# A change to a kernel

A Trainium2 kernel in Tile. Each change is traced through the code before it is run; then its result is given, and at the end why.

## The inputs

From the reference program:

~~~python
D_MODEL = 1024
BATCH = 1
SEQ = 512
DEPTH = 1
DEC_BATCH = 8
DEC_SEQ = 4
PAST_LEN = 4096
PAGE_SIZE = 128
BR_WIDTH = D_MODEL
N_BRANCH = 4
SSD_HEAD_DIM = 64
SSD_HEADS = BR_WIDTH // SSD_HEAD_DIM
SSD_GROUPS = 2
SSD_STATE = 128
SSD_CONV = 4
SSD_CONV_DIM = BR_WIDTH + 2 * SSD_GROUPS * SSD_STATE
S5_GROUP = 16
S5_GROUPS = BR_WIDTH // S5_GROUP
S5_STATE = 64
ML_HEADS = 4
ML_HEAD_DIM = BR_WIDTH // ML_HEADS
MEM_TOKENS = 256
XA_HEADS = 4
XA_HEAD_DIM = BR_WIDTH // XA_HEADS
CHUNK = 64
EPS = 1e-6
IN_SIZES = (BR_WIDTH, SSD_CONV_DIM, SSD_HEADS, BR_WIDTH, BR_WIDTH, BR_WIDTH, BR_WIDTH, BR_WIDTH,
            ML_HEADS, ML_HEADS, BR_WIDTH, BR_WIDTH, BR_WIDTH, BR_WIDTH, N_BRANCH * D_MODEL)
D_IN = sum(IN_SIZES)
kernel_name = 'hybrid_ssd_s5_mlstm_memxattn_step'
_first_inputs = setup_inputs
_narrow_inputs = setup_inputs
~~~

## The kernel

This version passes the check below. Parts that the changes do not touch are left out, as marked.

~~~python
from contextlib import ExitStack
import concourse.bass as bass
import concourse.tile as tile
from concourse import mybir
from concourse.masks import make_identity
from concourse._compat import with_exitstack
F32 = mybir.dt.float32
F32R = mybir.dt.float32r
AF = mybir.ActivationFunctionType
ALU = mybir.AluOpType
AX = mybir.AxisListType
PSUM = bass.MemoryType.PSUM
MUL, ADD, SUB, MAX, MIN = ALU.mult, ALU.add, ALU.subtract, ALU.max, ALU.min
P = 128
D = 1024
TP = 512
NB = 8
TS = 32
NT = TP + TS
HALF = NT // 2
NK = D // P
EPS = 1e-6
NEG = -1.0e30
GSQ = (0.7978845608028654 * 0.044715) ** 0.5
C_Z_SSD, C_XBC, C_DT, C_U, C_Z_S5 = 0, 1024, 2560, 2576, 3600
# ... lines 26 to 32 stand in the diff
    cst = ctx.enter_context(tc.tile_pool(name="cst", bufs=1))
    wp = ctx.enter_context(tc.tile_pool(name="wp", bufs=2))
    psg = ctx.enter_context(tc.tile_pool(name="psg", bufs=2, space=PSUM))
    pst = ctx.enter_context(tc.tile_pool(name="pst", bufs=4, space=PSUM))
    def ctile(shape, name, dt=F32):
        return cst.tile(shape, dt, name=name, tag=name)
# ... lines 39 to 45 left out
    def copy(eng, out, in_):
        if eng is S:
            S.copy(out, in_)
        else:
            eng.tensor_copy(out, in_)
    def tt(eng, out, a, b, op):
        eng.tensor_tensor(out, a, b, op)
    def stt(out, a, s, b, op0, op1):
        V.scalar_tensor_tensor(out, a, s, b, op0, op1)
    def cmul(e1, e2, outr, outi, ar, ai, br, bi, t1, t2):
        tt(e1, outr, ar, br, MUL)
        tt(e2, t1, ai, bi, MUL)
        tt(e1, outr, outr, t1, SUB)
        tt(e2, outi, ar, bi, MUL)
        tt(e1, t2, ai, br, MUL)
        tt(e2, outi, outi, t2, ADD)
    st0 = ctx.enter_context(ExitStack())
    x0 = st0.enter_context(tc.tile_pool(name="x0", bufs=2, side="right", reuse_waits="tile"))
    xn = []
    nrow = x0.tile([P, D], F32, name="nrow", tag="nrow", bufs=1)
    for c in range(5):
        xt = x0.tile([P if c < 4 else TS, D], F32, name="xt", tag=f"xt{c}", bufs=1)
# ... lines 68 to 94 left out
    def rsqrt_col(out, ss, scale):
        p, n = ss.shape
        G.tensor_scalar(out, ss, scale, EPS, MUL, ADD)
        tt(G, out, out, nhalf[0:p, :].to_broadcast([p, n]), ALU.pow)
    mneg = ctile([P, P], "mneg")
    G.memset(mneg, 0.0)
    G.affine_select(out=mneg, in_=mneg, pattern=[[1, P]], compare_op=ALU.is_ge, fill=NEG, base=0, channel_multiplier=-1)
    mnegs = ctile([TS, NB, 4], "mnegs")
    G.affine_select(out=mnegs, in_=mneg[0:TS, 0:TS].rearrange("p (b t) -> p b t", t=4), pattern=[[-4, NB], [0, 4]],
                    compare_op=ALU.is_ge, fill=NEG, base=0, channel_multiplier=1)
    mnegs = mnegs.rearrange("p b t -> p (b t)")
    bmask = ctile([P, NB, TS], "bmask")
    G.memset(bmask, 1.0)
    G.affine_select(out=bmask, in_=bmask, pattern=[[-4, NB], [1, TS]], compare_op=ALU.is_ge, fill=0.0, base=0,
                    channel_multiplier=0)
    G.affine_select(out=bmask, in_=bmask, pattern=[[4, NB], [-1, TS]], compare_op=ALU.is_ge, fill=0.0, base=3,
                    channel_multiplier=0)
    brow = ctile([96, NB], "brow")
    G.memset(brow, 1.0)
    G.affine_select(out=brow[0:TS], in_=brow[0:TS], pattern=[[-4, NB]], compare_op=ALU.is_ge, fill=0.0, base=0,
                    channel_multiplier=1)
    G.affine_select(out=brow[0:TS], in_=brow[0:TS], pattern=[[4, NB]], compare_op=ALU.is_ge, fill=0.0, base=3,
                    channel_multiplier=-1)
    V.tensor_copy(brow[32:64], brow[0:32])
    V.tensor_copy(brow[64:96], brow[0:32])
    e2 = ctile([112, 16], "e2", F32R)
    e2f = x0.tile([112, 16], F32, name="e2f", tag="e2f", bufs=1)
    tt(V, e2f, ident[0:112, 0:16], ident[0:112, 32:48], ADD)
    tt(V, e2f, e2f, ident[0:112, 64:80], ADD)
    tt(V, e2, e2f, ident[0:112, 96:112], ADD)
    xh = ctile([P, NK, NT], "xh", F32R)
# ... lines 126 to 132 stand in the diff
    def halves(t):
        return t.rearrange("p (a t) -> p a t", a=2)
    def unit(w, op, perm=False, raw=None, cols=HALF, nh=2, apart=False):
        if raw is None:
            raw = load(w)
        hi = wp.tile([P, NK, P], F32R, name="whi", tag="whi")
        lo = wp.tile([P, NK, P], F32R, name="wlo", tag="wlo")
# ... lines 140 to 144 left out
        S.copy(hv, rv)
        tt(V, lv, rv, hv.bitcast(F32), SUB)
        ps = psg.tile([P, 2, 512], F32, name="pu", tag="pu")
        xhi, xlo = op
        for a_ in (range(nh) if apart else (range(0, nh),)):
            for k in range(NK):
                for wt, xt, first in ((hi, xhi, k == 0), (hi, xlo, False), (lo, xhi, False)):
                    last = k == NK - 1 and wt is lo
# ... lines 153 to 155 left out
    def zgate(pool, c0, tag="zz", bufs=None):
        pu = unit(wcols(c0), x2)
        z = pool.tile([P, NT], F32, name="zz", tag=tag, bufs=bufs)
        S.activation(halves(z), pu[:, :, 0:HALF], AF.Tanh, scale=0.5)
        stt(halves(z), halves(z), 1.0, pu[:, :, 0:HALF], ADD, MUL)
        return z
    def put(hv, lv, v, scale):
        S.activation(hv, v, AF.Copy, scale=scale)
# ... lines 164 to 170 stand in the diff
            if i < NK:
                pg = unit(wcols(C_G + k * D + i * P), x2)
                g = ev.tile([P, NT], F32, name="gt", tag="gt")
                S.activation(halves(g), pg[:, :, 0:HALF], AF.Tanh, scale=0.5, bias=colh("b_gate", k * NK + i))
# ... lines 175 to 178 left out
            if i > NK:
                return
            g = gq[i - 1]
            pd = unit(I["w_down"][0, k][:, (i - 1) * P:i * P], o2)
            if first:
                stt(halves(merged[:, i - 1, :]), halves(g), 1.0, pd[:, :, 0:HALF], ADD, MUL)
            else:
                stt(halves(g), halves(g), 1.0, pd[:, :, 0:HALF], ADD, MUL)
                tt(G, merged[:, i - 1, :], merged[:, i - 1, :], g, ADD)
            yield
    def step(gen, n=1):
        for _ in range(n):
            next(gen, None)
    for c in range(5):
        n = P if c < 4 else TS
        sq = x0.tile([P, D], F32, name="sq", tag="sq")
        ss = x0.tile([P, 1], F32, name="ss", tag="ss")
        S.activation(sq[0:n], xn[c], AF.Square, accum_out=ss[0:n])
        r = x0.tile([P, 1], F32, name="r", tag="r")
        rsqrt_col(r[0:n], ss[0:n], 1.0 / D)
        stt(xn[c], xn[c], r[0:n], nrow[0:n], MUL, MUL)
        if c < 4:
            for hb in range(2):
# ... lines 202 to 204 left out
                ks_, cs_ = slice(4 * hb, 4 * hb + 4), slice(c * P, (c + 1) * P)
# ... lines 206 to 221 left out
    for nm, n in (("b_gate", 32), ("mem_norm", 8), ("ssd_conv_w", 48), ("ssd_conv_b", 12),
                  ("ssd_norm", 8), ("s5_glu_b", 8)):
        src = I[nm][0]
        if nm == "ssd_conv_w":
            src = src.rearrange("j (k p) -> (j k) p", p=P)
        else:
            src = src.rearrange("(k p) -> k p", p=P)
        dma(rowA[r0:r0 + n, :], src)
        offs[nm] = r0
        r0 += n
    colA = ctile([P, 116], "colA")
    colH = ctile([P, 116], "colH")
    pb = bank("pb")
# ... lines 235 to 239 left out
    dma(rowB[0:8, :], I["ml_norm"][0].rearrange("h (k p) -> (h k) p", p=P))
    sdr = ctile([40, 2], "sdr")
    dma(sdr[32:40, :], I["ssd_d"][0].rearrange("(k h) -> k h", h=2))
    V.tensor_copy(rowB[32:40, :].rearrange("p (h q) -> p h q", h=2), bc(sdr[32:40, :], 2, 64))
    colB = ctile([P, 40], "colB")
    pb = bank("pb")
    T.transpose(pb[:, 0:40], rowB, ident[0:40, 0:40])
    V.tensor_copy(colB, pb[:, 0:40])
    def col(nm, i):
        o = offs[nm] + i
        return colA[:, o:o + 1]
    def colh(nm, i):
        o = offs[nm] + i
        return colH[:, o:o + 1]
# ... lines 254 to 266 stand in the diff
    mlo = xm.tile([P, NK, 256], F32R, name="mlo", tag="mlo")
    xm0c = ExitStack()
    xm0 = xm0c.enter_context(tc.tile_pool(name="xm0", bufs=1, side="right", reuse_waits="tile"))
    for c in range(2):
        xt = xm0.tile([P, D], F32, name="mt", tag="mt", bufs=2)
        dma(xt, I["mem_prompt"][0, c * P:(c + 1) * P, :])
        sc = xm0.tile([P, 2], F32, name="msc", tag="msc")
        sq = xm0.tile([P, D], F32, name="msq", tag="msq")
        S.activation(sq, xt, AF.Square, accum_out=sc[:, 0:1])
        rsqrt_col(sc[:, 0:1], sc[:, 0:1], 1.0 / D)
        V.tensor_scalar(xt, xt, sc[:, 0:1], None, MUL)
        g0 = offs["mem_norm"]
        for hb in range(2):
# ... lines 280 to 282 left out
            ks_ = slice(4 * hb, 4 * hb + 4)
            cs_ = slice(c * P, (c + 1) * P)
            f = xm0.tile([P, 4, P], F32, name="mf", tag="mf")
            tt(V, f, pb.rearrange("p (a t) -> p a t", a=4), bc(colA[:, g0 + 4 * hb:g0 + 4 * hb + 4], 2, P), MUL)
            S.copy(mh[:, ks_, cs_], f)
            tt(V, mlo[:, ks_, cs_], f, mh[:, ks_, cs_].bitcast(F32), SUB)
# ... lines 289 to 313 stand in the diff
    mflat = merged.rearrange("p k t -> p (k t)")
    moff = [0]
    def mtemp(n):
        moff[0] += n
        assert moff[0] <= NK * NT
# ... lines 319 to 328 left out
    s5_loads = [(sdg, I["s5_d"][0].rearrange("(g c) -> g c", c=16)), (ldv[:, 0:2], I["s5_log_dt"][0].rearrange("(a b) -> a b", b=2))]
    for i, nm in enumerate(("re", "im")):
        s5_loads.append((arow[:, i, :], I["s5_a_" + nm][0].rearrange("(a b) n -> a (b n)", b=2)))
        s5_loads.append((bri[:, i], I["s5_b_" + nm][0].rearrange("(a b) n c -> (b n) a c", b=2)))
    for i, nm in enumerate(("re", "im")):
        for b in range(4):
            for g2 in range(2):
                s5_loads.append((crs[i][:, b, g2, :], I["s5_c_" + nm][0].rearrange("(b a h) c n -> b h a c n", b=4, h=2)[b, g2]))
        for q in range(2):
            s5_loads.append((hrs[:, i, q, :], I["state_s5_" + nm][0].rearrange("b (a h) n -> (b a) (h n)", h=2)[q * P:(q + 1) * P, :]))
    mu = mem_units()
    xk = xmc.enter_context(tc.tile_pool(name="xk", bufs=2, side="right", reuse_waits="tile"))
    pacc = pst.tile([P, 512], F32, name="pacc3", tag="bk")
    for b in range(NB):
        step(mu, 2)
        qm = xk.tile([P, 8, TS], F32, name="qmx", tag="qmx")
        tt(G, qm, qs, bc(bmask[:, b, :], 1, 8), MUL)
        kb = xk.tile([P, 2, D], F32, name="kb", tag="kb")
        dma(kb, I["cache_mem_k"][0, b].rearrange("(c p) h d -> p c (h d)", p=P))
        for dst, src in s5_loads[4 * b:4 * b + 4]:
            dma(dst, src)
        for h in range(4):
            kt_ = xk.tile([P, 2, 256], F32, name="kbt", tag="kbt")
# ... lines 352 to 356 left out
            copy(S if h % 2 else V, kt_.rearrange("p a m -> p (a m)"), pb)
            for dt in range(2):
                T.matmul(pacc[32 * h:32 * h + 32, 0:256], qm[:, 2 * h + dt, :], kt_[:, dt, :],
                         start=b == 0 and dt == 0, stop=b == 7 and dt == 1, tile_position=(0, 32 * h))
    xmc.close()
    xv = xac.enter_context(tc.tile_pool(name="xv", bufs=2, side="right", reuse_waits="tile"))
    xp = xac.enter_context(tc.tile_pool(name="xh", bufs=1, side="right", reuse_waits="tile"))
    sc = xv.tile([P, 2], F32, name="xss", tag="xss")
    V.tensor_reduce(sc[:, 0:1], pacc[:, 0:256], AX.X, MAX)
    V.tensor_scalar(sc[:, 0:1], sc[:, 0:1], -1.0 / 16.0, None, MUL)
    ps_ = xv.tile([P, 256], F32, name="pss", tag="pss", bufs=1)
    S.activation(ps_, pacc[:, 0:256], AF.Exp, scale=1.0 / 16.0, bias=sc[:, 0:1], accum_out=sc[:, 1:2])
    V.reciprocal(sc[:, 1:2], sc[:, 1:2])
    V.tensor_scalar(ps_, ps_, sc[:, 1:2], None, MUL)
    pb = bank("pps")
    for m in range(2):
        T.transpose(pb[:, m * P:(m + 1) * P], ps_[:, m * P:(m + 1) * P], ident)
    pts = xv.tile([P, 2, P], F32, name="pts", tag="pts", bufs=1)
# ... lines 375 to 390 stand in the diff
                    c = 2 * hb + a
                    S.activation(pr_[:, c, :], pb[:, a * 256:(a + 1) * 256], AF.Exp, scale=1.0 / 16.0,
                                 bias=sc[:, c:c + 1], accum_out=sc[:, 4 + c:5 + c])
# ... lines 394 to 409 stand in the diff
                y = zz[:, 0:TP]
                tt(V, y, y, pb, MUL)
                put(oh[:, 2 * h + dt, 0:TP], ol[:, 2 * h + dt, 0:TP], y, 0.5)
    s5c = ExitStack()
# ... lines 414 to 432 left out
    def s5_setup():
# ... lines 434 to 482 left out
        for m in (1, 2, 4):
            mr, mi = bc(pwr[:, m, :], 1, m), bc(pwi[:, m, :], 1, m)
# ... lines 485 to 513 left out
        tt(V, fi, fi, w3, SUB)
# ... lines 515 to 517 left out
        cmul(V, G, bbr, bbi, bc(fr, 2, 16), bc(fi, 2, 16), bri[:, 0], bri[:, 1], b1, b2)
        yield
        for cr, dst in zip(crs, (ctr, cti)):
# ... lines 521 to 523 left out
            S.copy(dst.rearrange("p (b a) c -> p b a c", b=4), pc.rearrange("p (b a c) -> p b a c", b=4, c=16))
        yield
        for ri in range(2):
            ph = bank("ph")
            for q in range(2):
                T.transpose(ph[:, q * P:(q + 1) * P], hrs[:, ri, q, :], ident)
            S.copy(h0[:, ri].rearrange("p b a -> p (b a)"), ph[:, 0:256])
        yield
        pd = bank("pd")
        T.transpose(pd[0:16, 0:64], sdg, ident[0:64, 0:64])
# ... lines 534 to 556 stand in the diff
            vb = xv.tile([P, D], F32, name="vb", tag="vb")
            dma(vb, I["cache_mem_v"][0, b, m * P:(m + 1) * P].rearrange("p h d -> p (h d)"))
            for h in range(4):
# ... lines 560 to 566 stand in the diff
    for dt in range(2):
        T.transpose(pb[:, dt * P:(dt + 1) * P], os2[:, dt * P:(dt + 1) * P], ident)
    yv = xv.tile([P, 8, TS], F32, name="yvx", tag="yvx", bufs=1)
    for dt in range(2):
        tt(V, yv.rearrange("p (h a) t -> p a h t", a=2)[:, dt], pb[:, dt * P:(dt + 1) * P].rearrange("p (h t) -> p h t", h=4),
           zs.rearrange("p (h a) t -> p a h t", a=2)[:, dt], MUL)
    put(oh[:, :, TP:NT], ol[:, :, TP:NT], yv, 0.5)
# ... lines 574 to 576 left out
    s5r = s5c.enter_context(tc.tile_pool(name="s5r", bufs=1, side="right", reuse_waits="tile"))
    def s5_in(f):
        pu = unit(wcols(C_U + f * P), x2, perm=True)
# ... lines 580 to 582 left out
        S.copy(uf[:, :, 8:42], pu[:, 0, 0:272].rearrange("p (k s) -> p s k", s=8))
        S.copy(uf[:, :, 42:72], pu[:, 1, 0:240].rearrange("p (k s) -> p s k", s=8))
        us = pu[:, 1, 240:272].rearrange("p (b t) -> p t b", t=4)
# ... lines 586 to 592 left out
    def s5_mats(f):
        gs = slice(4 * f, 4 * f + 4)
# ... lines 595 to 600 left out
        cmul(V, G, bm[:, 0], bm[:, 1], e4(pwr, 8), e4(pwi, 8), bbrf, bbif, q1[:, :, 0:8, :], q2[:, :, 0:8, :])
        bt = s5r.tile([P, 2, 4, P], F32, name="bt", tag="bt")
# ... lines 603 to 607 left out
        cm = s5r.tile([P, 8, 9, 16], F32, name="cm", tag="cm", bufs=2)
        cmv = cm.rearrange("p (a b) l c -> p a b l c", b=2)
# ... lines 610 to 614 left out
        for g2 in range(2):
            pr = slice(64 * g2, 64 * g2 + 64)
            tt(V, cmv[0:64, :, g2], q1[pr], q2[pr], SUB)
# ... lines 618 to 621 left out
        for g2 in range(2):
            pr = slice(64 * g2, 64 * g2 + 64)
            stt(cmv[64:128, :, g2], q1[pr], -1.0, q2[pr], MUL, SUB)
        bbs = s5r.tile([P, 4, 2, 16], F32, name="bbs", tag="bbs")
        for ri, src in enumerate((bbr, bbi)):
            for g2 in range(2):
                V.tensor_copy(bbs[64 * ri:64 * ri + 64, :, g2, :], src[64 * g2:64 * g2 + 64, gs])
        pk = bank("pk")
        for g2 in range(2):
            for a in range(4):
                T.matmul(pk[32 * a:32 * a + 16, g2 * P:(g2 + 1) * P], bbs[:, a, g2, :],
                         cm[:, 2 * a + g2, 0:8, :].rearrange("p l c -> p (l c)"), start=True, stop=True,
                         tile_position=(0, 32 * a))
        kt = s5r.tile([16, 8, P], F32, name="kt", tag="kt")
        for a in range(4):
            copy(S if a % 2 else V, kt[:, 2 * a:2 * a + 2, :].rearrange("p g x -> p (g x)"), pk[32 * a:32 * a + 16, 0:256])
        dk = s5r.tile([16, 8, 16], F32, name="dk", tag="bbs")
        tt(G, dk, bc(ident[0:16, 0:16], 1, 8), bc(d16[:, 8 * f:8 * f + 8], 2, 16), MUL)
        tt(G, kt[:, :, 0:16], kt[:, :, 0:16], dk, ADD)
        tp = s5r.tile([P, 8, P], F32, name="tp", tag="tp", bufs=2)
        G.memset(tp, 0.0)
# ... lines 643 to 649 stand in the diff
        for g in range(8):
            pr = slice(64 * (g % 2), 64 * (g % 2) + 64)
            for ri in range(2):
                T.matmul(pv[ri][pr, (g // 2) * 72:(g // 2) * 72 + 72], bt[:, ri, g // 2, pr], U[:, g, 8:80],
# ... lines 654 to 658 left out
        t1 = s5r.tile([P, 4, 64], F32, name="t1", tag="t1")
        t2 = s5r.tile([P, 4, 64], F32, name="t2", tag="t2")
        tt(V, gr, E[:, 0], vr, MUL)
        tt(V, t1, E[:, 1], vi, MUL)
        tt(G, gr, gr, t1, ADD)
        tt(V, gi, E[:, 0], vi, MUL)
        tt(V, t2, E[:, 1], vr, MUL)
        tt(G, gi, gi, t2, SUB)
# ... lines 667 to 673 left out
        t1 = s5r.tile([P, 4, 64], F32, name="t1", tag="t1")
        t2 = s5r.tile([P, 4, 64], F32, name="t2", tag="t2")
        t3 = s5r.tile([P, 4, 64], F32, name="t3", tag="t3")
        t4 = s5r.tile([P, 4, 64], F32, name="t4", tag="t4")
        tt(V, t1, E[:, 0], gr, MUL)
        tt(G, t2, E[:, 1], gi, MUL)
        tt(V, t3, E[:, 0], gi, MUL)
        tt(G, t4, E[:, 1], gr, MUL)
        for g2 in range(2):
            pr = slice(64 * g2, 64 * g2 + 64)
            tt(V, hsv[0:64, :, g2, 9:73], t1[pr], t2[pr], SUB)
            tt(V, hsv[64:128, :, g2, 9:73], t3[pr], t4[pr], ADD)
            for ri in range(2):
                V.tensor_copy(hsv[64 * ri:64 * ri + 64, :, g2, 0:8], h0[pr, ri, :, gs].rearrange("p b a -> p a b"))
        V.tensor_copy(hp[:, 8 * f:8 * f + 8], hs_[:, :, 72])
        p4 = (bc(pwr[:, 4, gs], 1, NB), bc(pwi[:, 4, gs], 1, NB))
        t1 = s5r.tile([P, NB, 4], F32, name="s1", tag="t1")
        t2 = s5r.tile([P, NB, 4], F32, name="s2", tag="t2")
        hnr, hni = hn[:, 0, :, gs], hn[:, 1, :, gs]
        cmul(V, V, hnr, hni, *p4, h0[:, 0, :, gs], h0[:, 1, :, gs], t1, t2)
# ... lines 694 to 696 left out
    def s5_y(f, U, cm, tp, hs_):
        yj = s5r.tile([P, 8, 72], F32, name="yj", tag="uf")
        for hb in range(2):
            py = bank("py")
            for g4 in range(4):
                g = 4 * hb + g4
                o = py[:, g4 * 72:(g4 + 1) * 72]
                T.matmul(o, tp[:, g, :], U[:, g, 0:72], start=True, stop=False)
                T.matmul(o, cm[:, g, 1:9, :].rearrange("p l c -> p (l c)"), hs_[:, g, 0:72], start=False, stop=True)
            S.copy(yj[:, 4 * hb:4 * hb + 4, :].rearrange("p g k -> p (g k)"), py[:, 0:288])
# ... lines 707 to 711 left out
    def s5_out(f, yt):
        pn = [bank("pn0"), bank("pn1")]
        T.matmul(pn[0][:, 0:272], permid, yt[:, :, 8:42].rearrange("p j k -> p k j"), start=True, stop=True)
        T.matmul(pn[1][:, 0:240], permid, yt[:, :, 42:72].rearrange("p j k -> p k j"), start=True, stop=True)
# ... lines 716 to 728 stand in the diff
    step(gd)
    for f in range(8):
        bt, cm, tp, E = mt_
        hs_ = s5_scan(f, us_[f], bt, E)
# ... lines 733 to 736 left out
        yt = s5_y(f, us_[f], cm, tp, hs_)
        if f < 6:
            us_.append(s5_in(f + 2))
        step(gd, (1, 2, 2, 2, 2, 1, 2, 2)[f])
    s5_out(7, yt)
    ph = bank("pho")
    T.transpose(ph[0:64, 0:P], hp, ident)
    ho = [s5r.tile([P, 4, P], F32, name="ho", tag=t) for t in ("sc1", "sc2")]
    S.copy(ho[0][0:64, 2, :], ph[0:64, 0:P])
    for ri in range(2):
        dma(O[6 + ri][0, 0], ho[0][0:64, 2, 64 * ri:64 * ri + 64])
# ... lines 748 to 750 left out
        S.copy(ho[ri][:, 0:2, :].rearrange("p q n -> p (q n)"), pq[:, 0:256])
        dma(O[13 + ri][0].rearrange("b (a h) n -> (b a) (h n)", h=2).rearrange("(q p) n -> p q n", p=P), ho[ri][:, 0:2, :])
    s5c.close()
    step(gd, 16)
    mid = ctx.enter_context(tc.tile_pool(name="mid", bufs=1, side="right", reuse_waits="tile"))
# ... lines 756 to 758 left out
    TMm = mtile([P, 4, P], "TMm")
# ... lines 760 to 762 left out
    def glu(gl):
# ... lines 764 to 766 left out
            yield
        for i in range(NK):
            pg = unit(I["s5_glu_w"][0][:, i * P:(i + 1) * P], o2)
# ... lines 770 to 776 stand in the diff
                yield
    with tc.tile_pool(name="sd", bufs=1, side="right", reuse_waits="tile") as sd:
        def dtile(shape, name, dt=F32):
# ... lines 780 to 787 left out
        step(gg, 2)
        raw = wp.tile([P, NK, P], F32, name="raw", tag="raw", bufs=3)
        G.memset(raw, 0.0)
        for d0, c0, n in ((0, C_DT, 16), (32, C_I, 4), (64, C_F, 4)):
            dma(raw[:, :, d0:d0 + n], I["w_in"][0][:, c0:c0 + n].rearrange("(k p) c -> p k c", p=P))
        pu = unit(None, x2, raw=raw)
        bcol = dtile([96, 4], "bcol")
        G.memset(bcol, 0.0)
        dma(bcol[0:16, 0:1], I["ssd_dt_bias"][0].rearrange("(h o) -> h o", o=1))
        dma(bcol[32:36, 0:1], I["b_igate"][0].rearrange("(h o) -> h o", o=1))
        dma(bcol[64:68, 0:1], I["b_fgate"][0].rearrange("(h o) -> h o", o=1))
        dma(bcol[0:16, 2:3], I["ssd_a_log"][0].rearrange("(h o) -> h o", o=1))
# ... lines 800 to 803 left out
        sqa = dtile([P, NT], "sqa")
        xs = dtile([P, 8, TS], "xs")
        zs = dtile([P, 8, TS], "zs")
# ... lines 807 to 810 left out
        sdpc = ExitStack()
# ... lines 812 to 817 left out
        def rows():
            with tc.tile_pool(name="sx", bufs=1, side="left", reuse_waits="tile") as sx:
# ... lines 820 to 973 left out
        def conv(ct):
            pu = unit(wcols(C_XBC + ct * P), x2)
# ... lines 976 to 998 left out
        for g in range(2):
# ... lines 1000 to 1004 left out
            for c in range(4):
                sl = slice(c * P, (c + 1) * P)
# ... lines 1007 to 1012 left out
        for j in range(8):
# ... lines 1014 to 1018 left out
            zz = zgate(sr, C_Z_SSD + j * P)
# ... lines 1020 to 1029 left out
            for h2 in range(2):
# ... lines 1031 to 1033 left out
                for c in range(4):
                    sl = slice(c * P, (c + 1) * P)
                    stt(M[:, h2, sl], pb[:, sl], TM[:, c, 32 + h:33 + h], mneg, SUB, MIN)
# ... lines 1037 to 1039 left out
            for c in range(4):
                sl = slice(c * P, (c + 1) * P)
                for h2 in range(2):
                    T.matmul(py[64 * h2:64 * h2 + 64, sl], xd[:, c, h2, :], M[:, h2, sl], start=True, stop=True)
            Y = sr.tile([P, TP], F32, name="Y", tag="Y", bufs=1)
            stt(Y, x, colB[:, 32 + j:33 + j], py, MUL, ADD)
# ... lines 1046 to 1057 left out
            S.copy(fo, pf[:, 0:P])
            dma(O[5][0, 0, 2 * j:2 * j + 2].rearrange("h q n -> (h q) n"), fo)
            pi = bank("pin")
            for c in range(1, 4):
                sl = slice(c * P, (c + 1) * P)
                T.matmul(pi[:, sl], SS[:, c - 1, :], BC[:, 2 + g, sl], start=True, stop=True)
            pe = bank("pea")
            T.matmul(pe[:, P:TP], head_pair(sr, j)[64:112], AH[64:112, P:TP], start=True, stop=True)
            ea = sr.tile([P, 3 * P], F32, name="ea", tag="ea", bufs=1)
# ... lines 1067 to 1079 stand in the diff
            pb = bank("pco")
            for a in range(4):
                T.transpose(pb[0:27, a * P:(a + 1) * P], cgat[:, q * 4 + a, :], ident)
            cvo = sr.tile([27, 512], F32, name="cvo", tag="M", bufs=1)
            S.copy(cvo, pb[0:27, :])
            dma(O[4][0, 0][:, q * 512:(q + 1) * 512], cvo[0:3, :])
            dma(O[11][0].rearrange("b j c -> (b j) c")[:, q * 512:(q + 1) * 512], cvo[3:27, :])
# ... lines 1087 to 1092 left out
        qs, ks, vs = (mq.tile([P, 8, TS], F32, name=n, tag=n) for n in ("qs", "ks", "vs"))
        def ml_qkv(h, dst):
            for t, keep, c0, sc in zip(dst, (qs, ks, vs), (C_Q, C_K, C_V), (1.0, 1.0 / 16.0, 1.0)):
                for dt in range(2):
                    pu = unit(wcols(c0 + h * 256 + dt * P), x2)
                    S.mul(halves(t[:, dt]), pu[:, :, 0:HALF], sc)
# ... lines 1099 to 1104 left out
        for g in range(2):
# ... lines 1106 to 1110 left out
            S.copy(bstk[0:TS, g, :], bf)
            tt(V, bstk[TS:2 * TS, g, :], bf, bstk[0:TS, g, :].bitcast(F32), SUB)
            S.copy(bstk[2 * TS:96, g, :], bf)
            V.tensor_copy(cbs[:, g, :], pb[0:TS, P:P + TS])
        Ms = sr.tile([TS, 16, TS], F32, name="Ms", tag="Ms", bufs=1)
        pb = bank("pms")
# ... lines 1117 to 1141 left out
        for b in range(NB):
# ... lines 1143 to 1149 left out
            for hb in range(2):
                so = sr.tile([P, 4, P], F32, name="so", tag="so", bufs=4)
                dma(so, I["state_ssd"][0, b, 8 * hb:8 * hb + 8].rearrange("(j h) q n -> (h q) j n", h=2))
# ... lines 1153 to 1156 left out
                S.copy(sT.rearrange("p a n -> p (a n)"), pb)
# ... lines 1158 to 1168 left out
                dma(O[12][0, b, 8 * hb:8 * hb + 8].rearrange("(j h) q n -> (h q) j n", h=2), so)
        py = bank("pys")
# ... lines 1171 to 1176 left out
                a = 2 * (j % 2)
                T.matmul(o, yis[:, a:a + 2, :].rearrange("p h q -> p (h q)"), ident[0:TS, 0:TS], start=True, stop=False)
                for h2 in range(2):
                    T.matmul(o[64 * h2:64 * h2 + 64], xds[:, 2 * j + h2, :], Ms[:, 2 * j + h2, :], start=False, stop=True)
# ... lines 1181 to 1191 stand in the diff
        gd = gate_down(0)
        step(gd, 2)
        pb = bank("pss")
        for c in range(5):
            n = P if c < 4 else TS
            T.matmul(pb[0:n, c:c + 1], sqa[:, c * P:c * P + n], ones[:, 0:1], start=True, stop=True)
# ... lines 1198 to 1201 left out
        rsqrt_col(rc, rc, 0.25 / D)
        pb = bank("prb")
        for c in range(4):
            T.matmul(pb[:, c * P:(c + 1) * P], rc[:, c:c + 1].to_broadcast([P, P]), ident, start=True, stop=True)
        rsc = sr.tile([P, NT], F32, name="rsc", tag="rsc", bufs=1)
        S.mul(rsc[:, 0:TP], pb, 0.5)
        pb = bank("prb")
# ... lines 1209 to 1216 stand in the diff
    os_, zs2 = (ml.tile([P, 8, TS], F32, name=n, tag=n) for n in ("os", "zs2"))
    nfin = ml.tile([P, 8], F32, name="nfin", tag="nfin")
    CE = 258
    with tc.tile_pool(name="mlr", bufs=1, side="right", reuse_waits="tile") as mr:
        for h in range(4):
            qh, kh, vh = qkv
            if h < 3:
                qkv = [(mq if h % 2 else mr).tile([P, 2, NT], F32, name=n, tag=n) for n in ("qh", "kh", "vh")]
# ... lines 1225 to 1229 left out
            W = mr.tile([P, TP], F32, name="W", tag="W")
            for c in range(4):
                sl = slice(c * P, (c + 1) * P)
                stt(W[:, sl], pa[:, sl], TMm[:, c, h:h + 1], mneg, ADD, MIN)
            S.activation(W, W, AF.Exp)
            pq = bank("pqk")
            for c in range(4):
                sl = slice(c * P, (c + 1) * P)
# ... lines 1238 to 1243 stand in the diff
                sl = slice(c * P, (c + 1) * P)
                pb = bank("pkv")
# ... lines 1246 to 1260 stand in the diff
                    p2 = bank("pn2")
                    for dt in range(2):
                        T.matmul(p2[:, 0:257], qh[:, dt, sl], cc[:, dt, 0:257], start=dt == 0, stop=dt == 1)
                    stt(nv, p2[:, 0:257], TMm[:, c, 32 + h:33 + h], nv, MUL, ADD)
# ... lines 1265 to 1271 stand in the diff
                        V.tensor_copy(cn[:, dt, 0:257], p3[:, 0:257])
                cc = cn
            dma(O[8][0, 0, h].rearrange("(a p) e -> p a e", p=P), cc[:, :, 0:256])
            V.tensor_copy(nfin[:, 2 * h:2 * h + 2], cc[:, :, 256])
            step(qg, 6)
            den = mr.tile([P, 4], F32, name="den", tag="den")
            stt(den, num[:, :, 256], -1.0, num[:, :, 256], MUL, MAX)
            tt(V, den, den, TMm[:, :, 96 + h], MAX)
# ... lines 1280 to 1282 left out
            to = mr.tile([P, 2, NT], F32, name="to", tag="to")
            sq = mr.tile([P, TP], F32, name="sqm", tag="sqm")
            for dt in range(2):
                pu = unit(wcols(C_O + h * 256 + dt * P), x2)
                S.activation(halves(to[:, dt]), pu[:, :, 0:HALF], AF.Tanh, scale=0.5)
# ... lines 1288 to 1292 left out
                stt(y, y, 1.0, pb, ADD, MUL)
                if dt == 0:
                    S.activation(sq, y, AF.Square)
                else:
                    s2 = mr.tile([P, TP], F32, name="sq2", tag="W")
                    S.activation(s2, y, AF.Square)
# ... lines 1299 to 1302 left out
            rc = mr.tile([P, 4], F32, name="rcm", tag="rcm")
            V.tensor_copy(rc, pb[:, 0:4])
            rsqrt_col(rc, rc, 0.25 / 256.0)
            pr = bank("prb")
            for c in range(4):
                T.matmul(pr[:, c * P:(c + 1) * P], rc[:, c:c + 1].to_broadcast([P, P]), ident, start=True, stop=True)
            for dt in range(2):
                zz = zgate(mr, C_Z_ML + h * 256 + dt * P)
# ... lines 1311 to 1317 stand in the diff
        k3 = stile([96, D], "k3", F32R)
        v3 = stile([96, 4, CE], "v3", F32R)
        vf = stile([TS, 4, CE], "vf")
        kf = ms.tile([TS, 4, 256], F32, name="kf", tag="km")
        G.memset(vf[:, :, 256:258], 1.0)
        for hb in range(2):
# ... lines 1324 to 1328 left out
            hs = slice(2 * hb, 2 * hb + 2)
# ... lines 1330 to 1333 left out
        S.copy(k3[0:TS], kff)
        S.copy(k3[TS:2 * TS], kff)
        tt(V, k3[2 * TS:96], kff, k3[0:TS].bitcast(F32), SUB)
        S.copy(v3[0:TS], vf)
        S.copy(v3[2 * TS:96], vf)
        tt(V, v3[TS:2 * TS], vf, v3[0:TS].bitcast(F32), SUB)
        pb = bank("pqs")
        for h in range(4):
            for dt in range(2):
                T.matmul(pb[0:TS, h * TS:(h + 1) * TS], ks[:, 2 * h + dt, :], qs[:, 2 * h + dt, :], start=dt == 0, stop=dt == 1)
# ... lines 1344 to 1351 left out
        p1 = bank("pi1")
# ... lines 1353 to 1358 left out
        pb = bank("pnr")
# ... lines 1360 to 1364 left out
        for b in range(NB):
# ... lines 1366 to 1369 left out
            for hb in range(2):
# ... lines 1371 to 1378 left out
                for a in range(4):
                    h = 2 * hb + a // 2
                    pb = bank("pcn")
                    T.matmul(pb[:, 0:CE], km[:, (4 * hb + a) * P:(4 * hb + a + 1) * P], v3[:, h, :], start=True, stop=True)
                    stt(cb[:, a, 0:257], cb[:, a, 0:257], dcm[:, 16 + 4 * b + h:17 + 4 * b + h], pb[:, 0:257], MUL, ADD)
                V.tensor_copy(nnew[:, b, 4 * hb:4 * hb + 4], cb[:, :, 256])
                dma(O[15][0, b, 2 * hb:2 * hb + 2].rearrange("h (a p) e -> p (h a) e", p=P), cb[:, :, 0:256])
        pb = bank("pnn")
# ... lines 1387 to 1391 left out
        dma(O[16][0].rearrange("b h (a p) -> (b h a) p", p=P), nr[:, 0, :])
        dma(O[9][0, 0].rearrange("h (a p) -> (h a) p", p=P), nr[0:8, 1, :])
        stt(nm[:, 0:257], pacc[:, 0:257], smc[:, 1:2], nm[:, 0:257], MUL, ADD)
        sc = stile([P, 4], "sc")
        stt(sc[:, 0:1], nm[:, 256:257], -1.0, nm[:, 256:257], MUL, MAX)
        tt(V, sc[:, 0:1], sc[:, 0:1], smc[:, 3:4], MAX)
        V.reciprocal(sc[:, 0:1], sc[:, 0:1])
# ... lines 1399 to 1404 left out
        V.tensor_scalar(hv, hv, sc[:, 0:1], None, MUL)
        hf = stile([P, 256], "hf")
        stt(hf, po[:, 0:256], 1.0, hv, ADD, MUL)
        S.activation(hv, hf, AF.Square, accum_out=sc[:, 1:2])
        rsqrt_col(sc[:, 1:2], sc[:, 1:2], 0.25 / 256.0)
        V.tensor_scalar(hf, hf, sc[:, 1:2], None, MUL)
        ph = bank("phs")
# ... lines 1412 to 1420 stand in the diff
    mlp.__exit__(None, None, None)
    mqp.__exit__(None, None, None)
# ... lines 1423 to 1429 stand in the diff
        xr, xf = (fo.tile([P, 5, D], F32, name=n, tag=n) for n in ("xr", "xf"))
        for c in range(5):
            dma(xr[:, c, :] if c < 4 else xr[0:TS, c, :],
                I["x_prompt"][0, c * P:(c + 1) * P, :] if c < 4 else I["x_sample"].rearrange("b t d -> (b t) d"))
        ss = fo.tile([P, 5, NK], F32, name="fss", tag="fss")
        G.memset(ss, 1.0)
        for i in range(NK):
            end = i == NK - 1
            cols = slice(i * P, (i + 1) * P)
            pu = unit(I["w_out"][0][:, cols], o2, apart=end)
            o = fo.tile([P, NT], F32, name="of", tag="of", bufs=2)
            for a in range(2):
                copy(S if a else V, o[:, a * HALF:(a + 1) * HALF], pu[:, a, 0:HALF])
            for c0, c1 in ((0, 2), (2, 4), (4, 5)) if end else ((0, 4), (4, 5)):
# ... lines 1444 to 1449 left out
                for c in range(c0, c1):
                    sq = fo.tile([P, P], F32, name="fsq", tag="fsq", bufs=4)
                    S.activation(sq[0:n], xr[0:n, c, cols], AF.Square, accum_out=ss[0:n, c, i:i + 1])
                tt(V if end else G, xf[0:n, c0:c1, cols], v, bc(fg[0:n, cols], 1, c1 - c0), MUL)
        sc = fo.tile([P, 5], F32, name="fsc", tag="fsc")
        for c0, c1 in ((0, 2), (2, 5)):
            V.tensor_reduce(sc[:, c0:c1], ss[:, c0:c1], AX.X, ADD)
            rsqrt_col(sc[:, c0:c1], sc[:, c0:c1], 1.0 / D)
            for c in range(c0, c1):
                n = P if c < 4 else TS
                if c % 2:
                    S.activation(xf[0:n, c], xf[0:n, c], AF.Copy, scale=sc[0:n, c:c + 1])
                else:
                    V.tensor_scalar(xf[0:n, c], xf[0:n, c], sc[0:n, c:c + 1], None, MUL)
                dma(O[0][0, c * P:(c + 1) * P, :] if c < 4 else O[1].rearrange("b t d -> (b t) d"), xf[0:n, c])
# ... lines 1465 to 1490 left out
    with _tile.TileContext(nc, schedule_with_timeline_sim=True) as tc:
# ... lines 1492 to 1494 left out
~~~

## The check

Each version is built for the chip and then run in the instruction-level simulator with its race detector on. The run must end, and the outputs must be finite and agree with the reference within bounds. A version can fail by a data race, a semaphore race, a deadlock, NaN or inf, wrong values, a read of memory that it has not written, or a refusal by the build. The simulator fills memory that was never written with NaN and refuses most reads of bytes that still belong to an earlier tile. Tile gives a tile its slot at its first write; tiles of one tag take their slots in the order in which the code first writes them, while other ready work may be reordered; a deadlock over slots is found when the kernel is built.

## Change 1, to the kernel above

~~~diff
--- before.py
+++ after.py
@@ -26,7 +26,7 @@
 C_Q, C_K, C_V, C_I, C_F, C_O, C_Z_ML = 4624, 5648, 6672, 7696, 7700, 7704, 8728
 C_QX, C_ZX, C_G = 9752, 10776, 11800
 @with_exitstack
-def hybrid_kernel(ctx: ExitStack, tc: tile.TileContext, I, O, dbg=None):
+def hybrid_kernel(ctx: ExitStack, tc: tile.TileContext, I, O):
     nc = tc.nc
     V, G, S, T = nc.vector, nc.gpsimd, nc.scalar, nc.tensor
     dma = nc.sync.dma_start
@@ -126,7 +126,7 @@
     xl = ctile([P, NK, NT], "xl", F32R)
     oh = ctile([P, NK, NT], "oh", F32R)
     ol = ctile([P, NK, NT], "ol", F32R)
-    stag = ctile([P, NK, NT], "stag")
+    kst = [cst.tile([P, 2, NT], F32R, name=f"kst{q}", tag=f"st{q}") for q in range(4)]
     merged = ctile([P, NK, NT], "merged")
     x2, o2 = (xh, xl), (oh, ol)
     ev = ctx.enter_context(tc.tile_pool(name="ev", bufs=2))
@@ -164,7 +164,7 @@
         stt(lv, v, scale, hv.bitcast(F32), MUL, SUB)
     def take(src, scale):
         for i in range(NK):
-            put(oh[:, i, :], ol[:, i, :], src[:, i, :], scale)
+            put(oh[:, i, :], ol[:, i, :], src[i], scale)
     def gate_down(k, first=False):
         gq = []
         for i in range(NK + 2):
@@ -254,13 +254,15 @@
     xp0c.close()
     xac = ExitStack()
     xa = xac.enter_context(tc.tile_pool(name="xa", bufs=1, side="right", reuse_waits="tile"))
-    kT = xa.tile([P, 8, 256], F32, name="kT", tag="kT")
-    vT = xa.tile([P, 2, D], F32, name="vT", tag="vT")
+    krow = [kst[i // 2][:, i % 2, 0:512].rearrange("p (r m) -> p r m", r=2) for i in range(NK)]
+    vh, vl = (xa.tile([P, 2, D], F32R, name=n, tag=n) for n in ("vh", "vl"))
     qs = xa.tile([P, 8, TS], F32, name="qxs", tag="qxs")
     zs = xa.tile([P, 8, TS], F32, name="zxs", tag="zxs")
     for i in range(3):
         pu = unit(wcols(C_QX + i * P), x2, raw=qraw[i])
-        S.copy(halves(stag[:, i, :]), pu[:, :, 0:HALF])
+        S.copy(halves(oh[:, i, :]), pu[:, :, 0:HALF])
+        tt(V, halves(ol[:, i, :]), pu[:, :, 0:HALF], halves(oh[:, i, :].bitcast(F32)), SUB)
+        V.tensor_copy(qs[:, i, :], pu[:, 1, 240:272])
     xmc = ExitStack()
     xm = xmc.enter_context(tc.tile_pool(name="xm", bufs=1, side="right", reuse_waits="tile"))
     mh = xm.tile([P, NK, 256], F32R, name="mh", tag="mh")
@@ -289,25 +291,27 @@
     xm0c.close()
     for i in range(3, NK):
         pu = unit(wcols(C_QX + i * P), x2)
-        S.copy(halves(stag[:, i, :]), pu[:, :, 0:HALF])
-    V.tensor_copy(qs, stag[:, :, TP:NT])
+        S.copy(halves(oh[:, i, :]), pu[:, :, 0:HALF])
+        tt(V, halves(ol[:, i, :]), pu[:, :, 0:HALF], halves(oh[:, i, :].bitcast(F32)), SUB)
+        V.tensor_copy(qs[:, i, :], pu[:, 1, 240:272])
     def mem_units():
         for i in range(16):
             pu = unit(I["w_mem_kv"][0][:, i * P:(i + 1) * P], (mh, mlo), cols=256, nh=1)
+            src = xm.tile([P, 256], F32, name="vfm", tag="vfm", bufs=2)
+            S.copy(src, pu[:, 0, 0:256])
             if i < 8:
-                src = kT[:, i, :]
-            else:
-                src = xm.tile([P, 256], F32, name="vfm", tag="vfm", bufs=2)
-            S.copy(src, pu[:, 0, 0:256])
+                S.copy(krow[i][:, 0], src)
+                tt(V, krow[i][:, 1], src, krow[i][:, 0].bitcast(F32), SUB)
             pb = bank("pmo")
             for c in range(2):
                 T.transpose(pb[:, c * P:(c + 1) * P], src[:, c * P:(c + 1) * P], ident)
             pv = pb[:, 0:256].rearrange("p (c d) -> p c d", c=2)
-            if i < 8:
-                mo = xm.tile([P, 2, P], F32, name="mo", tag="mo", bufs=2)
-            else:
-                mo = vT[:, :, (i - 8) * P:(i - 7) * P]
+            mo = xm.tile([P, 2, P], F32, name="mo", tag="mo", bufs=2)
             V.tensor_copy(mo, pv)
+            if i >= 8:
+                cs_ = slice((i - 8) * P, (i - 7) * P)
+                S.copy(vh[:, :, cs_], mo)
+                tt(V, vl[:, :, cs_], mo, vh[:, :, cs_].bitcast(F32), SUB)
             o = O[2 + i // 8][0, 0].rearrange("(c p) h d -> p c (h d)", p=P)
             dma(o[:, :, (i % 8) * P:(i % 8 + 1) * P], mo)
             yield
@@ -375,16 +379,18 @@
     V.tensor_copy(pts.rearrange("p m t -> p (m t)"), pb[:, 0:256])
     def heads_():
         for h in range(4):
-            qx = stag[:, 2 * h:2 * h + 2, :]
-            pr_ = xp.tile([P, 4, 256], F32, name="prb", tag="prb")
-            sc = xp.tile([P, 8], F32, name="xsc", tag="xsc")
+            qrow = slice(2 * h, 2 * h + 2)
+            qx = (oh[:, qrow], ol[:, qrow])
+            pr_ = xp.tile([P, 4, 256], F32, name="prb", tag="prb", bufs=2)
+            sc = xp.tile([P, 8], F32, name="xsc", tag="xsc", bufs=2)
             for hb in range(2):
                 pb = bank("psc")
                 for a in range(2):
                     c = 2 * hb + a
                     for dt in range(2):
-                        T.matmul(pb[:, a * 256:(a + 1) * 256], qx[:, dt, c * P:(c + 1) * P], kT[:, 2 * h + dt, :],
-                                 start=dt == 0, stop=dt == 1)
+                        for j, (rq, rk) in enumerate(((0, 0), (0, 1), (1, 0))):
+                            T.matmul(pb[:, a * 256:(a + 1) * 256], qx[rq][:, dt, c * P:(c + 1) * P], krow[2 * h + dt][:, rk],
+                                     start=dt == 0 and j == 0, stop=dt == 1 and j == 2)
                 V.tensor_reduce(sc[:, 2 * hb:2 * hb + 2], pb.rearrange("p (a m) -> p a m", a=2), AX.X, MAX)
                 V.tensor_scalar(sc[:, 2 * hb:2 * hb + 2], sc[:, 2 * hb:2 * hb + 2], -1.0 / 16.0, None, MUL)
                 for a in range(2):
@@ -394,16 +400,19 @@
             V.reciprocal(sc[:, 4:8], sc[:, 4:8])
             for c in range(4):
                 V.tensor_scalar(pr_[:, c, :], pr_[:, c, :], sc[:, 4 + c:5 + c], None, MUL)
-            pT = xp.tile([P, 2, TP], F32, name="pT", tag="pT")
+            ph, pl = (xp.tile([P, 2, TP], F32R, name=n, tag=n) for n in ("ph", "pl"))
             for m in range(2):
                 pb = bank("ppt")
                 for c in range(4):
                     T.transpose(pb[:, c * P:(c + 1) * P], pr_[:, c, m * P:(m + 1) * P], ident)
-                copy(S if m else V, pT[:, m, :], pb)
+                S.copy(ph[:, m, :], pb)
+                tt(V, pl[:, m, :], pb, ph[:, m, :].bitcast(F32), SUB)
             for dt in range(2):
                 pb = bank("ppv")
+                es = slice(h * 256 + dt * P, h * 256 + (dt + 1) * P)
                 for m in range(2):
-                    T.matmul(pb, vT[:, m, h * 256 + dt * P:h * 256 + (dt + 1) * P], pT[:, m, :], start=m == 0, stop=m == 1)
+                    for j, (v_, p_) in enumerate(((vh, ph), (vh, pl), (vl, ph))):
+                        T.matmul(pb, v_[:, m, es], p_[:, m, :], start=m == 0 and j == 0, stop=m == 1 and j == 2)
                 zz = zgate(xp, C_ZX + h * 256 + dt * P)
                 yield
                 V.tensor_copy(zs[:, 2 * h + dt, :], zz[:, TP:NT])
@@ -534,23 +543,19 @@
         V.tensor_copy(d16, pd[0:16, 0:64])
     hd = heads_()
     pacc = pst.tile([P, 512], F32, name="pacc4", tag="bk")
-    ev_ = stag[:, :, 0:512].rearrange("p f (r a k) -> p r f a k", r=2, a=4)
     def s5_rot(q):
-        fs = slice(2 * q, 2 * q + 2)
-        er, ei = ev_[:, 0, fs], ev_[:, 1, fs]
-        V.memset(er[:, :, :, 0:1], 1.0)
-        V.memset(ei[:, :, :, 0:1], 0.0)
+        er, ei = ev_[q][:, 0], ev_[q][:, 1]
+        G.memset(er[:, :, :, 0:1], 1.0)
+        G.memset(ei[:, :, :, 0:1], 0.0)
         for m in range(6):
             n = 1 << m
             t1, t2 = (mflat[:, (2 * q + i) * 256:(2 * q + i) * 256 + 8 * n].rearrange("p (f a k) -> p f a k", f=2, a=4) for i in range(2))
             wm = tuple(bc(pw8[:, ri, m, 8 * q:8 * q + 8].rearrange("p (f a) -> p f a", a=4), 3, n) for ri in range(2))
-            cmul(V, V, er[:, :, :, n:2 * n], ei[:, :, :, n:2 * n], er[:, :, :, 0:n], ei[:, :, :, 0:n], *wm, t1, t2)
+            cmul(G, G, er[:, :, :, n:2 * n], ei[:, :, :, n:2 * n], er[:, :, :, 0:n], ei[:, :, :, 0:n], *wm, t1, t2)
     su = s5_setup()
     for b in range(NB):
         step(hd)
-        step(su, 3)
-        if b > 4:
-            s5_rot(b - 5)
+        step(su, 2)
         pm = xv.tile([P, 8, TS], F32, name="pmx", tag="qmx")
         tt(G, pm, pts.rearrange("p m (h t) -> p (m h) t", h=4), bc(bmask[:, b, :], 1, 8), MUL)
         for m in range(2):
@@ -560,7 +565,12 @@
                 T.matmul(pacc[32 * h:32 * h + 32, 0:256], pm[:, 4 * m + h, :], vb[:, h * 256:(h + 1) * 256],
                          start=b == 0 and m == 0, stop=b == 7 and m == 1, tile_position=(0, 32 * h))
     step(hd, 16)
-    s5_rot(3)
+    step(su, 4)
+    stp = [cst.tile([P, 2, NT], F32, name=f"st{q}", tag=f"st{q}") for q in range(4)]
+    stag = [stp[i // 2][:, i % 2] for i in range(NK)]
+    ev_ = [t[:, :, 0:512].rearrange("p f (r a k) -> p r f a k", r=2, a=4) for t in stp]
+    for q in range(4):
+        s5_rot(q)
     os2 = xv.tile([P, 256], F32, name="os2", tag="pss", bufs=1)
     V.tensor_copy(os2, pacc[:, 0:256])
     pb = bank("pxo")
@@ -643,7 +653,7 @@
         for q in range(8):
             s = 7 - q
             dma(tp[16 * q:16 * q + 16, :, 16 * s:P], kt[:, :, 0:P - 16 * s])
-        return bt, cm, tp, ev_[:, :, f]
+        return bt, cm, tp, ev_[f // 2][:, :, f % 2]
     def s5_scan(f, U, bt, E):
         gs = slice(4 * f, 4 * f + 4)
         pv = [bank("pvr"), bank("pvi")]
@@ -716,13 +726,11 @@
         T.matmul(pn[1][:, 240:272], permid, yt[:, 0:4, 0:8].rearrange("p j b -> p b j"), start=True, stop=True)
         for a in range(2):
             y = pn[a][:, 0:HALF]
-            ga = stag[:, f, a * HALF:(a + 1) * HALF]
+            ga = stag[f][:, a * HALF:(a + 1) * HALF]
             S.activation(ga, y, AF.Square, scale=GSQ)
             stt(ga, ga, 0.7978845608028654, y, ADD, MUL)
             S.activation(ga, ga, AF.Tanh)
             stt(ga, ga, 1.0, y, ADD, MUL)
-        if dbg and "yb" in dbg:
-            dma(dbg["yb"][f * P:(f + 1) * P, :], stag[:, f, :])
     us_, mt_, yt = [s5_in(0)], s5_mats(0), None
     step(gd)
     us_.append(s5_in(1))
@@ -770,7 +778,7 @@
             sg = gl.tile([P, NT], F32, name="sg", tag="sg")
             S.activation(halves(sg), pg[:, :, 0:HALF], AF.Tanh, scale=0.5, bias=colh("s5_glu_b", i))
             stt(sg, sg, 1.0, zq[i], ADD, MUL)
-            tt(G, stag[:, i, :], stag[:, i, :], sg, MUL)
+            tt(G, stag[i], stag[i], sg, MUL)
             yield
             if i < NK - 2:
                 zq.append(zgate(gl, C_Z_S5 + (i + 2) * P, bufs=2))
@@ -1067,13 +1075,11 @@
             S.copy(ea, pe[:, P:TP])
             tt(V, ea, ea, pi[:, P:TP], MUL)
             tt(G, Y[:, P:TP], Y[:, P:TP], ea, ADD)
-            if dbg and "ssdy" in dbg:
-                dma(dbg["ssdy"][j * P:(j + 1) * P, 0:TP], Y)
-            tt(V, stag[:, j, 0:TP], Y, zz[:, 0:TP], MUL)
+            tt(V, stag[j][:, 0:TP], Y, zz[:, 0:TP], MUL)
             if j == 0:
-                S.activation(sqa[:, 0:TP], stag[:, j, 0:TP], AF.Square)
+                S.activation(sqa[:, 0:TP], stag[j][:, 0:TP], AF.Square)
             else:
-                S.activation(Y, stag[:, j, 0:TP], AF.Square)
+                S.activation(Y, stag[j][:, 0:TP], AF.Square)
                 tt(G, sqa[:, 0:TP], sqa[:, 0:TP], Y, ADD)
             step(gd)
         for q in range(3):
@@ -1181,11 +1187,10 @@
         ys = sr.tile([P, 8, TS], F32, name="ys", tag="ys", bufs=1)
         tt(V, ys, xs, bc(colB[:, 32:40], 2, TS), MUL)
         tt(V, ys, ys, py[:, 0:256].rearrange("p (j t) -> p j t", j=8), ADD)
-        if dbg and "ssdy" in dbg:
-            for j in range(8):
-                dma(dbg["ssdy"][j * P:(j + 1) * P, TP:NT], ys[:, j, :])
-        tt(V, stag[:, :, TP:NT], ys, zs, MUL)
-        S.activation(ys, stag[:, :, TP:NT], AF.Square)
+        for q in range(4):
+            qs_ = slice(2 * q, 2 * q + 2)
+            tt(V, stp[q][:, :, TP:NT], ys[:, qs_], zs[:, qs_], MUL)
+            S.activation(ys[:, qs_], stp[q][:, :, TP:NT], AF.Square)
         V.tensor_reduce(sqa[:, TP:NT], ys.rearrange("p j t -> p t j"), AX.X, ADD)
         step(gd, 17)
         step(qg, 6)
@@ -1209,8 +1214,8 @@
         T.matmul(pb[:, 0:TS], rc[0:TS, 4:5].to_broadcast([TS, P]), ident[0:TS, 0:TS], start=True, stop=True)
         S.mul(rsc[:, TP:NT], pb[:, 0:TS], 0.5)
         for i in range(NK):
-            stt(stag[:, i, :], stag[:, i, :], col("ssd_norm", i), rsc, MUL, MUL)
-            put(oh[:, i, :], ol[:, i, :], stag[:, i, :], 1.0)
+            stt(stag[i], stag[i], col("ssd_norm", i), rsc, MUL, MUL)
+            put(oh[:, i, :], ol[:, i, :], stag[i], 1.0)
         srp.__exit__(None, None, None)
     mlp = tc.tile_pool(name="mls", bufs=1, side="right", reuse_waits="tile")
     ml = mlp.__enter__()
@@ -1238,6 +1243,9 @@
                 for dt in range(2):
                     T.matmul(pq[:, sl], kh[:, dt, sl], qh[:, dt, sl], start=dt == 0, stop=dt == 1)
             tt(V, W, W, pq, MUL)
+            Wh, Wl = (mr.tile([P, TP], F32R, name=n, tag=n) for n in ("Wh", "Wl"))
+            S.copy(Wh, W)
+            tt(V, Wl, W, Wh.bitcast(F32), SUB)
             num = mr.tile([P, 4, CE], F32, name="num", tag="num")
             cc = None
             for c in range(4):
@@ -1246,15 +1254,16 @@
                 for dt in range(2):
                     T.transpose(pb[:, dt * P:(dt + 1) * P], kh[:, dt, sl], ident)
                     T.transpose(pb[:, 256 + dt * P:256 + (dt + 1) * P], vh[:, dt, sl], ident)
-                kt_ = mr.tile([P, 256], F32, name="ktk", tag="ktk", bufs=2)
-                vt = mr.tile([P, CE], F32, name="vtk", tag="vtk", bufs=2)
-                vw = mr.tile([P, CE], F32, name="vwk", tag="vwk", bufs=2)
-                S.copy(kt_, pb[:, 0:256])
-                G.memset(vt[:, 256:258], 1.0)
-                V.tensor_copy(vt[:, 0:256], pb[:, 256:512])
-                V.tensor_scalar(vw, vt, TMm[:, c, 64 + h:65 + h], None, MUL)
+                kth, ktl = (mr.tile([P, 256], F32R, name=n, tag=n, bufs=2) for n in ("kth", "ktl"))
+                vth, vtl = (mr.tile([P, CE], F32R, name=n, tag=n, bufs=2) for n in ("vth", "vtl"))
+                put(kth, ktl, pb[:, 0:256], TMm[:, c, 64 + h:65 + h])
+                G.memset(vth[:, 256:258].bitcast(F32), 1.0)
+                G.memset(vtl[:, 256:258].bitcast(F32), 0.0)
+                S.copy(vth[:, 0:256], pb[:, 256:512])
+                tt(V, vtl[:, 0:256], pb[:, 256:512], vth[:, 0:256].bitcast(F32), SUB)
                 p1 = bank("pn1")
-                T.matmul(p1[:, 0:257], W[:, sl], vt[:, 0:257], start=True, stop=True)
+                for j, (w_, v_) in enumerate(((Wh, vth), (Wh, vtl), (Wl, vth))):
+                    T.matmul(p1[:, 0:CE], w_[:, sl], v_, start=j == 0, stop=j == 2)
                 nv = num[:, c, 0:257]
                 S.copy(nv, p1[:, 0:257])
                 if c:
@@ -1265,7 +1274,8 @@
                 cn = mr.tile([P, 2, CE], F32, name="cc", tag="cc", bufs=2)
                 for dt in range(2):
                     p3 = bank("pcu")
-                    T.matmul(p3[:, 0:257], kt_[:, dt * P:(dt + 1) * P], vw[:, 0:257], start=True, stop=True)
+                    for j, (k_, v_) in enumerate(((kth, vth), (kth, vtl), (ktl, vth))):
+                        T.matmul(p3[:, 0:CE], k_[:, dt * P:(dt + 1) * P], v_, start=j == 0, stop=j == 2)
                     if c:
                         stt(cn[:, dt, 0:257], cc[:, dt, 0:257], dcm[:, 4 * c + h:4 * c + h + 1], p3[:, 0:257], MUL, ADD)
                     else:
@@ -1311,7 +1321,7 @@
                 V.tensor_copy(zs2[:, 2 * h + dt, :], zz[:, TP:NT])
                 y = to[:, dt, 0:TP]
                 stt(y, y, colB[:, 2 * h + dt:2 * h + dt + 1], zz[:, 0:TP], MUL, MUL)
-                tt(V, stag[:, 2 * h + dt, 0:TP], y, pr, MUL)
+                tt(V, stag[2 * h + dt][:, 0:TP], y, pr, MUL)
     with tc.tile_pool(name="mss", bufs=1, side="right", reuse_waits="tile") as ms:
         def stile(shape, name, dt=F32):
             return ms.tile(shape, dt, name=name, tag=name)
@@ -1412,9 +1422,8 @@
         for dt in range(2):
             T.transpose(ph[:, dt * P:(dt + 1) * P], hf[:, dt * P:(dt + 1) * P], ident)
         tt(V, zs2, zs2, bc(colB[:, 0:8], 2, TS), MUL)
-        for dt in range(2):
-            tt(V, stag[:, :, TP:NT].rearrange("p (h a) t -> p a h t", a=2)[:, dt], ph[:, dt * P:(dt + 1) * P].rearrange("p (h t) -> p h t", h=4),
-               zs2.rearrange("p (h a) t -> p a h t", a=2)[:, dt], MUL)
+        for h in range(4):
+            tt(V, stp[h][:, :, TP:NT], ph[:, 0:256].rearrange("p (d h t) -> p h d t", d=2, h=4)[:, h], zs2[:, 2 * h:2 * h + 2], MUL)
         step(gd, 17)
         gd = gate_down(2)
         step(gd, 2)
@@ -1423,7 +1432,7 @@
     take(stag, 0.25)
     for _ in gd:
         pass
-    take(merged, 0.5)
+    take([merged[:, i] for i in range(NK)], 0.5)
     with tc.tile_pool(name="fo", bufs=1, side="right", reuse_waits="tile") as fo:
         fg = fo.tile([P, D], F32, name="fg", tag="fg")
         dma(fg, I["final_norm"].rearrange("(o d) -> o d", o=1).to_broadcast([P, D]))
~~~

### Trace

1. The hunks in order.
- The signature drops `dbg`.
- `stag` (one cst tile) becomes four `kst` tiles [P,2,NT] F32R, tags st0 to st3.
- `take` indexes `src[i]`.
- `kT`/`vT` become `krow` views of `kst` plus `vh`, `vl` in xa. The query projection goes to `oh`/`ol` and `qs`.
- `mem_units` splits K and V into high and low parts.
- `heads_` uses three-product matmuls, with `prb`/`xsc` at bufs=2 and new tags ph, pl.
- `s5_rot` moves to G and runs after the loop. `su` is stepped 2 per trip plus 4. `stp` tiles reuse tags st0 to st3 as F32.
- `s5_mats`, `s5_out`, `glu`, SSD and norm index the `stag` list; the dbg DMAs go.
- mLSTM gets Wh, Wl, kth, ktl, vth, vtl and CE-wide matmuls.
- The sample outputs are written per `stp[q]`. `take(merged)` gets a list.

2. Queries. For i=0, `S.copy(halves(oh[:, i, :]), pu[:, :, 0:HALF])` writes 544 elements of row 0, and the V subtraction writes `ol`. Its only PSUM input is `pu`. Tokens 512 to 543 fall in half 1 at 512-272=240, so `pu[:, 1, 240:272]` matches the old `stag[:, :, TP:NT]`. The same holds for i=3 and i=7, so all eight rows of `qs`, `oh` and `ol` are written before `mu` or `hd` starts.

3. Is `oh` overwritten while scores still need it? Head h reads rows 2h and 2h+1 in its score matmuls. Only afterwards, in its dt loop, does `put(oh[:, 2 * h + dt, 0:TP], ...)` write those rows. For h=0 rows 0,1 are read and then overwritten; h=1 reads rows 2,3, and h=3 reads 6,7. The columns TP:NT are replaced by the later `put(oh[:, :, TP:NT], ...)`. The write after read is on a tracked tile, so it waits.

4. K layout. `krow[i]` is `kst[i // 2][:, i % 2, 0:512]` split as r=2, m=256. i=0 uses tile 0 row 0, i=5 uses tile 2 row 1, and i=7 uses tile 3 row 1. `mem_units` writes r=0 by S and r=1 by V for i<8. `step(mu, 2)` runs eight times, which makes 16 yields; body 15 is emitted before yield 16. For i>=8, `vh`/`vl` columns (i-8)*128 are filled from `mo`, ending at 1024. Both are complete before `hd` starts. The score is qh*kh + qh*kl + ql*kh, with `start` at dt=0, j=0 and `stop` at dt=1, j=2. The a=1 group opens after a=0 has closed in the same bank, so cleared bits do not hurt a=0.

5. Does the later `qh, kh, vh = qkv` rebind the `vh` that the generators see? The name is shared through the enclosing scope. `heads_` has 4*2=8 yields and is stepped 8+16=24 times, so it has ended; `mem_units` has emitted its last body too. The rebinding comes later and harms neither.

6. Tag reuse. `kst[q]` has its last reader in head q's score matmuls. `stp` is created after `step(hd, 16)`, and its first write is `G.memset(er...)` in `s5_rot(q)`. The slot frees when those matmuls end; they depend on nothing that `stp` writes, so no slot cycle arises. No later line touches `krow`. The sizes are equal: 2*544*4=4352 bytes, four of them 17408, as old `stag` had.

7. `s5_rot` contents. `ev_[q]` is p r f a k. For m=0, n=1 it writes column 1 from column 0; m=3 writes 8:16; m=5, n=32 writes 32:64. All 64 columns exist. Temps use `mflat[:, (2q+i)*256 : +8n]`, at most 256 wide, so q=3 ends at 2048, inside 4352. GpSimd touches only SBUF here and each core stays on its own partitions. `ev_[f // 2][:, :, f % 2]` gives p r a k, which `E[:, 0]` needs.

8. Is `s5_setup` finished after 20 resumes instead of 24? The printed part shows three yields, then d16's write with no later yield printed; lines 434 to 482 and others are left out, so the yield count cannot be formed. The passing code already read `pw8` in `s5_rot(0)` after 18 resumes. The tail needs the yields to number fewer than 20 in all, which the printed lines do not contradict.

9. `stag` as F32 list. `s5_out` writes both halves of `stag[f]`, 0:544, after `s5_scan(f)` has used E of that row, since `s5_y` and `s5_out` follow the scan. Columns TP:NT of `stp` are therefore written before `glu` reads them. The SSD writes split ys rows 2q, 2q+1 into `stp[q]`, covering 8 rows. In the mLSTM tail, ph column d*128+h*32+t goes to row 2h+d, as the old `(h a)` view did.

10. Softmax part. `S.copy(ph[:, m, :], pb)` then the V subtraction give [P,512] rows. The products vh*ph, vh*pl, vl*ph use start at m=0, j=0 and stop at m=1, j=2. Rotation of `prb` over two slots has no reader outside its head.

11. mLSTM algebra. Before, k^T(w*v); now `put(kth, ktl, pb[:, 0:256], TMm[:, c, 64 + h:65 + h])` forms w*k split in two, times v split in two. The ones column gives w*k summed, equal to k times the old `vw[:, 256]`=w. `p1` keeps unscaled v. Copy with a [P,1] scale is ACTIVATE's scale*in, and the Trainium skill's ScalarE page allows a per-partition scale operand. V's stt has one PSUM tensor input, and an SBUF pointer scalar starting at partition 0.

12. Unwritten bytes at column 257? `G.memset(vth[:, 256:258].bitcast(F32), 1.0)` and the 0.0 in `vtl` cover 256 and 257, and 0:256 comes from S and V. So `v_` at 258 columns is fully written, and 258*4=1032 bytes fit in a bank. Could the build demand that F32R operands be produced as F32R? 1.0 and 0.0 are exact under any rounding, so values are safe; no printed line shows such a check, and the Trainium skill does not say. It remains a small build risk.

13. Space. xa is unchanged at 16384 bytes for K/V. xp grows by 4096 (prb), 4096 (pl beyond pT) and a small sc. mr grows by 4096 (Wh, Wl) and 2048 (kth, ktl at 4096 against 2048); vth, vtl replace vt, vw equally. Totals cannot be formed with the pool lines left out.

14. Removed `dbg`: both printed users are gone; the call site is left out.

15. Weighing: no certain fault was met. The riskiest new access is `s5_rot` writing `stp` in the slots of `kst`, closed by `step(hd, 16)` exhausting all readers first. What remains is space in xp and mr, the yield count, and the bitcast memsets. A pass is the forecast.

Verdict before the run: it passes the check (chance of passing: 77 in 100).

### Result

The version passed the check.

## Why change 1 passed

A near version was refused by the build:

~~~text
AssertionError: activation partition size mismatch: AP[0] has 128 partitions, AP[1] has 8 partitions
  line 1502, in kernel: hybrid_kernel(tc, ins, outs)
  line 1436, in hybrid_kernel: take(merged, 0.5)
  line 167, in take: put(oh[:, i, :], ol[:, i, :], src[i], scale)
  line 163, in put: S.activation(hv, v, AF.Copy, scale=scale)
~~~

From that version to this one:

~~~diff
--- before.py
+++ after.py
@@ -545,5 +545,4 @@
     pacc = pst.tile([P, 512], F32, name="pacc4", tag="bk")
     def s5_rot(q):
-        fs = slice(2 * q, 2 * q + 2)
         er, ei = ev_[q][:, 0], ev_[q][:, 1]
         G.memset(er[:, :, :, 0:1], 1.0)
@@ -1434,5 +1433,5 @@
     for _ in gd:
         pass
-    take(merged, 0.5)
+    take([merged[:, i] for i in range(NK)], 0.5)
     with tc.tile_pool(name="fo", bufs=1, side="right", reuse_waits="tile") as fo:
         fg = fo.tile([P, D], F32, name="fg", tag="fg")
~~~

The change makes `take` read `src[i]` instead of `src[:, i, :]`, but `take` has two kinds of caller. `stag` is now a Python list built by `stp[i // 2][:, i % 2]`, so `stag[i]` is a [128, 544] view. `merged` is still one tile, `ctile([P, NK, NT], "merged")`, whose first axis is the partition.

In the near version `take(merged, 0.5)` made `src[0]` index that partition axis. This left a view of shape [8, 544], with 8 now in the partition place. `put` gives it to `S.activation(hv, v, AF.Copy, scale=scale)`, where `hv` is `oh[:, i, :]` with 128 partitions. The build refused it: "AP[0] has 128 partitions, AP[1] has 8 partitions". The deciding rule comes from the message: the activation's output and input must have equal partition counts. The skill page on SBUF says that an operand's partitions come from dim 0, which fits.

This version calls `take([merged[:, i] for i in range(NK)], 0.5)`. Each of the eight entries is [128, 544], so `src[i]` means the same as the old slice. Nothing else in the near version's difference touches an operand. The passing run covers the build and the simulator; a chip run was not run.

The trace in hindsight. The forecast was right. No step closed the risk that broke the near version: step 1 notes that "`take(merged)` gets a list" and no later step compares `merged[i]` with `merged[:, i]`. The steps on the `kst`/`stp` slot reuse, the K layout and `pw8` addressed other risks soundly.

Step 14 is false: "both printed users are gone". The diff removes three printed `dbg` blocks, one for "yb" and two for "ssdy". Step 1 is wrong in one item: `s5_mats` does not index the `stag` list, it returns `ev_[f // 2][:, :, f % 2]`, a view built from `stp`, as step 7 says.

Step 8 rested on left-out yields and step 13 on left-out pool lines. The pass settles that the build accepts the bitcast memsets and the space, that 20 resumes of `su` give correct outputs, and that the left-out call site works without `dbg`.

To carry over. When a helper's indexing changes from `src[:, i, :]` to `src[i]` because one buffer became a list of tiles, check every caller, since on a caller that is still a single tile the bare index selects a partition.
